# A change to a kernel

A Trainium2 kernel in raw Bass. Each change is traced through the code before it is run; then its result is given, and at the end why.

## The inputs

From the reference program:

~~~python
D_MODEL = 1024
BATCH = 1
SEQ = 512
DEPTH = 1
D_MIX = D_MODEL
HEAD_DIM = 64
D_ATTN = D_MIX // 2
N_HEADS = D_ATTN // HEAD_DIM
D_CONV = D_MIX - D_ATTN
D_IN = 3 * D_ATTN + 2 * D_CONV
CONV_WIDTH = 31
DILATED_BRANCHES = ((128, 1), (512, 4), (2048, 16))
ATTN_BLOCK = 128
N_GROUPS = 4
EXPERTS_PER_GROUP = 8
N_EXPERTS = N_GROUPS * EXPERTS_PER_GROUP
TOP_K_INNER = 2
D_EXPERT = D_MODEL // 2
MOE_BLOCK = 256
NORM_EPS = 1e-6
N_MOD = 6
CHUNK = 64
Q_BLOCK = 128
N_META = 16
SB_HEADS = 8
SB_HEAD_DIM = 64
GLA_HEADS = 4
GLA_HEAD_DK = 128
GLA_HEAD_DV = 256
GATE_RANK = 16
GATE_TAU = 16.0
D_FF = 2816
CONV_W = 3
N_BRANCHES = 2
EPS = 1e-6
SB_WIDTH = SB_HEADS * SB_HEAD_DIM
GLA_K_WIDTH = GLA_HEADS * GLA_HEAD_DK
GLA_V_WIDTH = GLA_HEADS * GLA_HEAD_DV
IN_WIDTHS = (SB_WIDTH, SB_WIDTH, SB_WIDTH, GLA_K_WIDTH, GLA_K_WIDTH, GLA_V_WIDTH, GLA_V_WIDTH, GATE_RANK, N_BRANCHES * D_MODEL)
_drawn_inputs = setup_inputs
def setup_inputs(seed=0):
    out = dict(first_inputs(seed))
    for name, value in second_inputs(seed + 1).items():
        if name != "x":
            out[name + "_2"] = value
    return out
def setup_inputs(seed=0):
    import zlib
    import numpy as np
    out = dict(_drawn_inputs(seed))
    spreads = {}
    factors = {'b_mod': 2.709,
     'g_norm1': 5.246,
     'conv_b': 8.0,
     'conv_ln_g': 7.401,
     'conv_ln_b': 7.242,
     'g_norm2': 3.135,
     'b_router_group': 8.0,
     'b_router_expert': 7.546,
     'gla_head_norm_2': 4.907,
     'norm_mix_post_2': 3.483,
     'norm_ffn_pre_2': 3.2,
     'conv_b_2': 5.098,
     'norm_ffn_post_2': 4.93}
    for name, (base, spread) in spreads.items():
        noise = np.random.default_rng([zlib.crc32(name.encode()), seed]).standard_normal(out[name].shape)
        drawn = base * np.exp(spread * noise) if base else spread * noise
        out[name] = __import__('jax').numpy.asarray(drawn.astype(out[name].dtype))
    for name, factor in factors.items():
        out[name] = (out[name] * factor).astype(out[name].dtype)
    return out
~~~

## The kernel

This version passes the check below. Parts that the changes do not touch are left out, as marked.

~~~python
import math
from contextlib import ExitStack
import concourse.bass as bass
from concourse import mybir
ALU = mybir.AluOpType
ACT = mybir.ActivationFunctionType
F32 = mybir.dt.float32
I32 = mybir.dt.int32
F32R = mybir.dt.float32r
U32 = mybir.dt.uint32
AX_X = mybir.AxisListType.X
P = 128
D = 1024
KT = D // P
SEQ = 512
TT = SEQ // P
META = 16
L2 = SEQ + META
HALF = L2 // 2
# ... lines 20 to 25 left out
CM = 512 // P
SLOPES = [2.0 ** (-8.0 * (h + 1) / HEADS) for h in range(HEADS)]
GROUPS, PER_GROUP, EXPERTS, FE = 4, 8, 32, 512
BR = 64
# ... lines 30 to 35 left out
GH, DK, DV = 4, 128, 256
LEVELS = 7
FF = 2816
FM = FF // P
# ... lines 40 to 50 left out
        dst = slot[:, 0:KT * width].rearrange("p (k n) -> p k n", k=KT)
        return dst, w[:, c0:c0 + width].rearrange("(k p) n -> p k n", p=P)
    return make
# ... lines 54 to 60 stand in the diff
            "y": nc.dram_tensor("expert_rows", (BLOCKS * BR, D), F32, kind="Internal").ap(),
        }
        place = [0]
        def region(n):
            place[0] += n
            assert place[0] <= fixed, place[0]
# ... lines 67 to 71 left out
        before = region(P)
# ... lines 73 to 76 left out
        convw2 = region(3 * FM)
        small = region(640)
        res = region(TT * D).rearrange("p (t n) -> p t n", t=TT)
        meta = region(D)
        gt2 = region(D)
        counter = [COMPUTE_SEMAPHORES.start]
        def semaphores(cx):
            def sem(name):
                counter[0] += 1
                return cx.enter_context(nc.semaphore(name, num=counter[0] - 1))
            return sem, lambda name: cx.enter_context(nc.semaphore(name))
# ... lines 88 to 96 left out
        g = dict(semaphores=semaphores, table_zeroed=table_zeroed, shift_in=shift_in, expert_arrived=expert_arrived,
                 nc=nc, a=a, psum=psum, dram=scratch, ring=ring, constants=constants, gt2=gt2, ident=ident, ones=ones, before=before,
                 upto=upto, future=future, cols1=cols1, convw=convw, convw2=convw2, small=small, res=res, meta=meta,
# ... lines 100 to 106 stand in the diff
                    g["hTP"], parts1.weights = hTP, weights1
                    input_projection(g)
            with nc.sbuf_tensor("attention_memory", [P, 16400], F32) as late:
# ... lines 110 to 114 left out
        parts_memory = ctx.enter_context(nc.sbuf_tensor("parts_memory", [P, tokens2 + weights2], F32R))
# ... lines 116 to 121 left out
        with nc.sbuf_tensor("combine_memory", [P, 5 * D], F32) as rows_memory:
            g["rows_memory"] = rows_memory
            experts(g)
        with nc.sbuf_tensor("linear_memory", [P, 14410], F32) as arena:
# ... lines 126 to 131 left out
        g["xP"] = ctx.enter_context(nc.sbuf_tensor("mix_parts", [P, 2, KT, L2], F32R))[:, :, :, :]
        g["arena"] = ctx.enter_context(nc.sbuf_tensor("mix_memory", [P, 5960], F32))
# ... lines 134 to 164 left out
class Mods:
# ... lines 166 to 169 left out
        self.rows = [flat[:, at + i * 2048:at + (i + 1) * 2048] for i in range(COLUMN_SLOTS)]
        self.w, self.arrived, self.column_arrived, self.read = g["a"]["w_mod"][0], arrived, column_arrived, {}
    def load_rows(self, sp, k):
        sp.dma_start(self.rows[k % COLUMN_SLOTS], self.w[k * P:(k + 1) * P, 0:2048]).then_inc(
# ... lines 174 to 177 left out
    def load(self, sp, c):
# ... lines 179 to 182 left out
        sp.dma_start(dst, src).then_inc(self.arrived[c % MOD_SLOTS], 16)
    def use(self, eng, c):
        eng.wait_ge(self.arrived[c % MOD_SLOTS], 16 * ((c - 4) // MOD_SLOTS + 1))
# ... lines 186 to 188 left out
def mod_step(g, dve, step, w, chunk, k):
    acc = g["modacc"][:, 512 * chunk:512 * chunk + 512]
    step(dve.scalar_tensor_tensor(out=acc, in0=w[:, k, :], scalar=g["csil"][:, k:k + 1], in1=acc,
                                  op0=ALU.mult, op1=ALU.add))
# ... lines 193 to 205 left out
def input_projection(g):
    nc, a, psum, arena = g["nc"], g["a"], g["psum"], g["arena"]
    mods, parts, small, hTP, res = g["mods"], g["parts1"], g["small"], g["hTP"], g["res"]
# ... lines 209 to 217 left out
    squares = arena[:, 10240:10240 + D]
# ... lines 219 to 232 left out
    ss, rstd = small[:, 8:12], small[:, 12:16]
# ... lines 234 to 240 left out
    with ExitStack() as cx:
# ... lines 242 to 250 left out
        ready, taken = sem("projection_in_psum"), sem("projection_taken")
# ... lines 252 to 337 left out
        def _(act):
            def normed_row(k):
# ... lines 340 to 343 left out
                act.activation(hTP[:, 0, k, :], psum[:, 4 + k % 4, :], ACT.Identity, bias=modc[:, k:k + 1],
                               scale=A[:, k:k + 1]).then_inc(h_high, 1)
# ... lines 346 to 501 left out
        last = pe.transpose(g["psum"][:, 4 + k % 4, t * P:(t + 1) * P], g["xn"][:, t, k * P:(k + 1) * P], g["ident"])
    return last
def idle_products(g, pe, bank, count):
    for _ in range(count):
# ... lines 506 to 515 left out
def attention_and_conv(g):
    nc, a, psum, arena = g["nc"], g["a"], g["psum"], g["arena"]
# ... lines 518 to 529 left out
    squares = flat[:, 10240:12288].rearrange("p (m n) -> p m n", m=CM)
# ... lines 531 to 538 left out
    with ExitStack() as cx:
# ... lines 540 to 546 left out
        mean_ps, cent, sq, var_ps = sem("mean_in_psum"), sem("centred"), sem("squared"), sem("variance_in_psum")
# ... lines 548 to 747 left out
def output_and_routing(g, sem, dma_sem):
    nc, a, psum, late, dram = g["nc"], g["a"], g["psum"], g["late"], g["dram"]
    mixA, y, modacc, res = g["mixA"], g["y"], g["modacc"], g["res"]
    ident, ones, small = g["ident"], g["ones"], g["small"]
    gt1, sh2, sc2 = (modacc[:, o:o + D] for o in (2048, 3072, 4096))
    g2, squares = modacc[:, 0:D], modacc[:, D:2 * D]
# ... lines 754 to 756 left out
    tmp = late[:, 2064:3088].rearrange("p (i n) -> p i n", i=2)
# ... lines 758 to 760 left out
    ss, rstd, eps_col = small[:, 8:12], small[:, 12:16], small[:, 56:57]
# ... lines 762 to 785 left out
    both, earlier, where = tiles(EXPERTS), tiles(EXPERTS), tiles(EXPERTS)
# ... lines 787 to 800 left out
    ready, taken = sem("mix_in_psum"), sem("mix_taken")
# ... lines 802 to 833 left out
    def route_pe(pe):
# ... lines 835 to 884 left out
        rows = lambda x: x.rearrange("p t n -> p (t n)")
# ... lines 886 to 893 left out
    def route_act(act):
        act.wait_ge(vr, 1)
        act.activation(deviation, variance, ACT.Sqrt).then_inc(rt, 1)
        for m in range(CM):
            act.wait_ge(z_ok, m + 1)
            act.activation(y[:, m, :], y[:, m, :], ACT.Silu, bias=col(g, "conv_ln_b")[:, m:m + 1],
                           scale=col(g, "conv_ln_g")[:, m:m + 1]).then_inc(conv_out, 1)
# ... lines 901 to 918 left out
        step = Steps(dve, dstep)
# ... lines 920 to 978 left out
        step(dve.scalar_tensor_tensor(out=sc2.rearrange("p (k n) -> p k n", k=KT), in0=sc2.rearrange("p (k n) -> p k n", k=KT),
                                      scalar=1.0, in1=strided(g2, KT), op0=ALU.add, op1=ALU.mult))
# ... lines 981 to 1025 left out
        step(dve.scalar_tensor_tensor(out=counted, in0=is_twin, scalar=-float(BR), in1=counts, op0=ALU.mult, op1=ALU.add))
# ... lines 1027 to 1030 left out
        step(dve.scalar_tensor_tensor(out=spot, in0=is_spot, scalar=twin[:, 0:1], in1=spot, op0=ALU.mult, op1=ALU.subtract))
        step(dve.tensor_tensor(spot, spot, iota[:, 0:EXPERTS], ALU.add))
        step(dve.scalar_tensor_tensor(out=sent, in0=spot, scalar=TWIN + 0.5, in1=spot, op0=ALU.is_ge, op1=ALU.add))
        step(dve.tensor_tensor(sent, sent, is_twin, ALU.add))
        step(dve.scalar_tensor_tensor(out=shift, in0=sent, scalar=-float(BR), in1=ends[:, 0:EXPERTS], op0=ALU.mult, op1=ALU.add))
        step(dve.tensor_scalar(shift, shift, float((FIRST_MORE - 1) * BR), None, ALU.add))
        step(dve.scalar_tensor_tensor(out=where, in0=by_tile(is_twin), scalar=-float(BR), in1=ranks, op0=ALU.mult, op1=ALU.add))
        step(dve.scalar_tensor_tensor(out=over, in0=where, scalar=BR - 0.5, in1=by_tile(shift), op0=ALU.is_ge, op1=ALU.mult))
        step(dve.tensor_tensor(where, over, where, ALU.add))
        step(dve.scalar_tensor_tensor(out=where, in0=by_tile(sent), scalar=float(BR), in1=where, op0=ALU.mult, op1=ALU.add))
# ... lines 1041 to 1046 left out
        step(dve.scalar_tensor_tensor(out=counted, in0=is_twin, scalar=surplus[:, 0:1], in1=counts, op0=ALU.mult, op1=ALU.subtract))
        step(dve.scalar_tensor_tensor(out=counted, in0=is_spot, scalar=surplus[:, 0:1], in1=counted, op0=ALU.mult, op1=ALU.subtract))
# ... lines 1049 to 1065 left out
        step = Steps(dve, late_step)
# ... lines 1067 to 1093 left out
def load_expert(g, sp, i, e=None):
# ... lines 1095 to 1101 left out
def experts(g):
    nc, psum, dram, late, arena = g["nc"], g["psum"], g["dram"], g["late"], g["arena"]
# ... lines 1104 to 1130 left out
    with ExitStack() as cx:
# ... lines 1132 to 1209 left out
        def _(pe):
# ... lines 1211 to 1243 left out
            def down(b, slot, arrived):
                pe.wait_ge(ht_ok, b + 1)
                wait(pe, y_sb, b)
                pe.wait_ge(w_in[slot], arrived)
                w = slots[slot].rearrange("p (k n) -> p k n", k=4)
                for q in range(4):
                    for h in range(2):
                        last = pe.matmul(psum[half(h), BY, :], hT[:, q * BR:(q + 1) * BR], w[:, q, 512 * h:512 * h + 512],
                                         start=(q == 0), stop=(q == 3))
                last.then_inc(w_read, 1)
# ... lines 1254 to 1358 left out
        def _(dve):
# ... lines 1360 to 1383 left out
            def take_y(b):
                dve.wait_ge(w_read, b * 3 + 3)
                j, stored = stored_before(b)
# ... lines 1387 to 1448 left out
    def __init__(self, g, chunks, pieces, arrived, high_ok, low_ok, raw_at=0):
        self.ring = g["ring"].rearrange("p s n -> p (s n)")[:, raw_at:raw_at + RAW_SLOTS * RAW]
        self.chunks, self.pieces, self.arrived = chunks, pieces, arrived
# ... lines 1452 to 1454 left out
        self.last = [max(p for p, piece in enumerate(pieces) if piece[0] == c) for c in range(len(chunks))]
# ... lines 1456 to 1476 left out
        c, cut, _, _, shape = self.pieces[p]
# ... lines 1478 to 1493 left out
        c, _, _, before, _ = self.pieces[p]
        act.wait_ge(self.arrived[c % RAW_SLOTS], 16 * (c // RAW_SLOTS + 1))
        if before in self.done:
# ... lines 1497 to 1505 left out
        _, out = self.views(p, 1)
# ... lines 1507 to 1519 left out
def later_weights(g):
# ... lines 1521 to 1523 left out
    def add(chunk, *cuts):
        chunks.append(chunk)
        for cut, k, where, before in cuts:
            pieces.append((len(chunks) - 1, cut, where, before, k))
# ... lines 1528 to 1561 left out
    rows = [cut_of(0, 2, 512), cut_of(2, 2, 512)]
# ... lines 1563 to 1584 left out
def three(pe, out, x, w, start, stop):
    pe.matmul(out, x(0), w(0), start=start, stop=False)
    pe.matmul(out, x(0), w(1), start=False, stop=False)
    return pe.matmul(out, x(1), w(0), start=False, stop=stop)
def turned(pe, out, w, x, lo, width, k_tiles=KT, m0=0):
    for k in range(k_tiles):
        last = three(pe, out, lambda part: w(part)[:, k, m0:m0 + P], lambda part: x(part)[:, k, lo:lo + width],
                     k == 0, k == k_tiles - 1)
# ... lines 1593 to 1601 left out
        last = pe.matmul(out[at:at + META, :], lead[:, k, :], w[:, k, :], start=(k < 4), stop=(k >= 4))
# ... lines 1603 to 1605 left out
        last = dve.tensor_tensor(dst, dst, src[LEAD_GROUP * i:LEAD_GROUP * i + META, :], ALU.add)
# ... lines 1607 to 1611 left out
def combine(g, sem, dma_sem):
    a, psum, rows_memory, dram = g["a"], g["psum"], g["rows_memory"], g["dram"]
    res, meta, ident, small = g["res"], g["meta"], g["ident"], g["small"]
# ... lines 1615 to 1618 left out
    squares, meta_squares = ring[:, 0:D], g["arena"][:, 4096:5120]
    hn = late[:, 2064:4112].rearrange("p (i n) -> p i n", i=2)
    gfin, gpre = late[:, 5136:6160], late[:, 6160:7184]
    ss, rstd, ss2, rstd2 = small[:, 8:12], small[:, 12:16], small[:, 16:21], small[:, 24:29]
# ... lines 1623 to 1669 left out
        step = Steps(dve, dstep)
        def add(t):
            dve.wait_ge(mixed_ps, t + 1)
            for half in range(2):
                c = slice(512 * half, 512 * half + 512)
                last = dve.tensor_tensor(res[:, t, c], res[:, t, c], psum[:, BANKS[t + 1] + half, :], ALU.add)
            last.then_inc(mixed, 1)
# ... lines 1677 to 1741 left out
    def finish_act(act):
# ... lines 1743 to 1746 left out
        def first_half(t):
# ... lines 1748 to 1750 left out
            act.activation(rstd[:, t:t + 1], ss[:, t:t + 1], ACT.Sqrt, bias=eps_col, scale=1.0 / D).then_inc(root, 1)
# ... lines 1752 to 1775 left out
    def finish_pe(pe, n):
# ... lines 1777 to 1779 left out
        def mix(t):
# ... lines 1781 to 1790 left out
            for half in range(2):
                rows = slice(BR * half, BR * half + BR)
# ... lines 1793 to 1824 left out
Z_AT = {3: 0, 2: 128, 1: 384, 0: 768}
Z_META = 1280
Z_ALL = Z_META + L2
K_ROWS, LATER_KEYS = META + 2 * P, META + 2 * P
def stick_breaking(g):
    nc, a, psum, arena, big = g["nc"], g["a"], g["psum"], g["arena"], g["big"]
# ... lines 1831 to 1853 left out
    with ExitStack() as cx:
        sem, dma_sem = g["semaphores"](cx)
        ready, taken, zeroed = sem("sb_projection_in_psum"), sem("sb_projection_taken"), sem("sb_pads_set")
# ... lines 1857 to 1859 left out
        r_ps, arg_ok, w_ok, pv_ps, pv_sb = sem("rest_in_psum"), sem("exponent_ready"), sem("stick_weights_ready"), sem("sb_out_in_psum"), sem("sb_out_ready")
# ... lines 1861 to 1867 left out
        def _(pe):
            for n in range(EARLY):
                pe.nop().then_inc(ready, 1)
            def project(n):
                first, m, i = outputs[n]
                w = parts.use(pe, first + m)
                if n >= 8:
                    pe.wait_ge(taken, n - 7)
# ... lines 1876 to 1879 left out
            def project_rows(r):
                c, t = row_outputs[r]
                n = len(outputs) + r
                pe.wait_ge(taken, n - 3)
# ... lines 1884 to 1892 left out
                cols = token_columns(t)
                for j in range(2):
                    w = parts.use(pe, V_AT + 2 * c + j)
                    for k in range(4):
                        last = three(pe, psum[:, row_bank(n), 0:256], lambda part: hnP[:, part, 4 * j + k, cols],
# ... lines 1898 to 1902 left out
            for n in range(EARLY, len(outputs)):
                project(n)
# ... lines 1905 to 1911 stand in the diff
                    parts.read_by(GQ_AT + h // 2, q_ps, h + 1)
            def scores(h):
                for n, (i, r, bank, at) in enumerate(PIECES):
                    row = slice(HD * r, HD * r + HD)
# ... lines 1916 to 1919 left out
                    elif i == "x":
# ... lines 1921 to 1926 left out
            def rest(h):
                s = sbuf[:, h % 2, :]
                pe.wait_ge(sp_ok, h + 1)
                for n, i in enumerate(RESTS):
# ... lines 1931 to 1935 left out
                    elif i == "x":
# ... lines 1937 to 1946 left out
            def values(h):
# ... lines 1948 to 1951 left out
                if h:
                    pe.wait_ge(pv_sb, 3 * h)
# ... lines 1954 to 1964 left out
            pe.wait_ge(taken, 16)
# ... lines 1966 to 1969 left out
            pe.wait_ge(taken, len(outputs) + len(row_outputs))
# ... lines 1971 to 1982 left out
        def _(act):
            def take_projection(n):
# ... lines 1985 to 1998 left out
                last.then_inc(taken, 1)
                if half == 1:
                    parts.high(act, first + m + W_SLOTS)
            def take_rows(r):
# ... lines 2003 to 2007 left out
                rows = P if t < TT else META
                act.activation(v[0:rows, t, c * 256:(c + 1) * 256], psum[0:rows, row_bank(n), 0:256], ACT.Copy).then_inc(taken, 1)
# ... lines 2010 to 2026 left out
            def take(h):
                lo = 64 * (h % 2)
                act.wait_ge(pv_ps, 3 * h + 2)
                act.activation(sbT[lo:lo + 64, h // 2, META:], psum[0:HD, 5, :], ACT.Copy).then_inc(pv_sb, 1)
                act.wait_ge(pv_ps, 3 * h + 3)
                act.wait_ge(q_ps, h + 1)
                act.activation(sbT[lo:lo + 64, h // 2, 0:META], psum[0:HD, 6, 0:META], ACT.Copy).then_inc(pv_sb, 1)
                act.activation(gq[:, h // 2, (h % 2) * HALF:(h % 2 + 1) * HALF], psum[:, 6, META:META + HALF], ACT.Copy,
                               scale=DK ** -0.5).then_inc(q_sb, 1)
# ... lines 2036 to 2057 left out
        def _(dve):
# ... lines 2059 to 2094 left out
            def exponent(h, n):
# ... lines 2096 to 2098 left out
                if i == "m":
                    rows, lo, w = META, Z_META, META
                elif i == "x":
                    rows, lo, w = META, Z_META + META, 512
                else:
                    rows, lo, w = P, Z_AT[i], (TT - i) * P
# ... lines 2105 to 2138 left out
def gated_linear(g):
    nc, a, psum, arena, big, small = g["nc"], g["a"], g["psum"], g["arena"], g["big"], g["small"]
    parts, hnP, ones, ident = g["parts"], g["hnP"], g["ones"], g["ident"]
    GW = GH * L2
# ... lines 2143 to 2164 left out
    squares = arena[:, o + GW:o + GW + DV]
    masks = g["gt2"][:, 0:LEVELS * P].rearrange("p (l n) -> p l n", l=LEVELS)
    xor = g["gt2"][:, LEVELS * P:LEVELS * P + P]
    rows = g["gt2"]
# ... lines 2169 to 2171 left out
    ss, rstd = small[:, 344:348], small[:, 348:352]
# ... lines 2173 to 2186 left out
    with ExitStack() as cx:
        sem, dma_sem = g["semaphores"](cx)
        ready, taken, small_in = sem("gla_projection_in_psum"), sem("gla_projection_taken"), dma_sem("gate_weights_loaded")
# ... lines 2190 to 2198 left out
        sq, var, root = sem("out_squares"), sem("out_variance"), sem("out_root")
# ... lines 2200 to 2212 left out
        def _(pe):
# ... lines 2214 to 2247 left out
            def value_rows(r):
# ... lines 2249 to 2257 left out
                cols = token_columns(t)
# ... lines 2259 to 2322 left out
        def _(act):
# ... lines 2324 to 2382 left out
            for c, (c0, n) in enumerate(span):
# ... lines 2384 to 2386 left out
                for h in range(GH):
                    if 4 * c + h:
                        act.wait_ge(sq, 4 * c + h)
                    act.activation(squares[0:n, :], psum[0:n, 1 + h // 2, (h % 2) * DV:(h % 2 + 1) * DV], ACT.Square,
                                   accum_out=ss[0:n, h:h + 1]).then_inc(sq, 1)
                act.wait_ge(var, c + 1)
                act.activation(rstd[0:n, :], rstd[0:n, :], ACT.Sqrt).then_inc(root, 1)
# ... lines 2394 to 2407 left out
        def _(dve):
# ... lines 2409 to 2415 left out
                step(dve.scalar_tensor_tensor(out=masks[:, l, :], in0=xor, scalar=1.0, in1=g["before"], op0=ALU.is_equal,
                                              op1=ALU.mult))
# ... lines 2418 to 2442 left out
            def add_lead(c):
                n = ROWS + row_outputs.index((c, TT))
                dve.wait_ge(taken, n + 1)
# ... lines 2446 to 2479 left out
            for c, (c0, n) in enumerate(span):
# ... lines 2481 to 2492 left out
                dve.wait_ge(sq, 4 * c + 4)
                if c:
                    dve.wait_ge(rows_act, c)
                dve.tensor_scalar(rstd[0:n, :], ss[0:n, :], 1.0 / DV, EPS, ALU.mult, ALU.add).then_inc(var, 1)
                dve.wait_ge(root, c + 1)
                dve.reciprocal(rstd[0:n, :], rstd[0:n, :]).then_inc(inverse, 1)
# ... lines 2499 to 2501 left out
                for h in range(GH - BY_ACT):
                    last = dve.tensor_scalar(rows[0:n, h * DV:(h + 1) * DV], psum[0:n, 1 + h // 2, (h % 2) * DV:(h % 2 + 1) * DV],
                                             rstd[0:n, h:h + 1], None, ALU.mult)
# ... lines 2505 to 2512 left out
class PostNorm:
    def __init__(self, g, sem, small_at, meta_first=False):
        self.g, s, self.meta_first = g, g["small"], meta_first
        self.parts = s[:, small_at:small_at + 10].rearrange("p (t n) -> p t n", n=2)
        self.ss, self.rstd = s[:, small_at + 10:small_at + 15], s[:, small_at + 15:small_at + 20]
        self.sq, self.var, self.root, self.added = sem("row_squares"), sem("row_variance"), sem("row_root"), sem("rows_added")
    def rows(self, t):
# ... lines 2520 to 2547 stand in the diff
def mix_and_project(g):
    nc, a, psum, arena, big, small = g["nc"], g["a"], g["psum"], g["arena"], g["big"], g["small"]
    parts, hnP, xP, ident, sbT, oT = g["parts"], g["hnP"], g["xP"], g["ident"], g["sbT"], g["oT"]
# ... lines 2551 to 2554 left out
    gpre = big[:, 7656:7656 + D]
    tmp = big[:, 8680:8680 + 2 * HALF].rearrange("p (i n) -> p i n", i=2)
    gain = g["gt2"]
    part, squares = arena[:, 0:D], arena[:, D:2 * D]
    hn = arena[:, 2 * D:4 * D].rearrange("p (i n) -> p i n", i=2)
    ss, rstd = small[:, 400:405], small[:, 405:410]
    BANKS = [0, 1, 2, 3]
    tokens, linear, stick = lambda i: hnP[:, i], lambda i: xP[:, i], lambda i: sbP[:, i]
    GR, GLA, SBG, GOUT, SBO, END = 0, 16, 32, 48, 64, 80
    EARLY = TT + 1
    half = lambda x, n: x[:, n // 2, UP_PARTS[n % 2][0]:sum(UP_PARTS[n % 2])]
    bank = lambda n: psum[:, BANKS[n % 4], 0:UP_PARTS[n % 2][1]]
    gate_of = lambda n: tmp[:, n % 2, 0:UP_PARTS[n % 2][1]]
    with ExitStack() as cx:
        sem, dma_sem = g["semaphores"](cx)
        loads = dma_sem("mix_gain_loaded")
        ready, gate_ok, taken = sem("mixing_in_psum"), sem("gate_ready"), sem("mixing_taken")
# ... lines 2572 to 2574 left out
        wo_ps = sem("wo_in_psum")
        sq2, var2, root2, hn_ok, hn_ps = (sem("h2_squares"), sem("h2_variance"), sem("h2_root"), sem("hn2_ready"),
                                          sem("hn2T_in_psum"))
# ... lines 2578 to 2584 stand in the diff
            n, c = (P, META + (t - 1) * P) if t else (HISTORY, META - HISTORY)
            return (xP[:, i, 4 * h:4 * h + 4, c:c + n],
                    psum[:, 4 + 2 * (t % 2) + h, :].rearrange("p (k n) -> p k n", k=4)[:, :, 0:n])
        @block.tensor
        def _(pe):
            def output(n, first, group, x, k_tiles=KT, tiles=1):
# ... lines 2591 to 2594 left out
                if before >= GOUT:
                    pe.wait_ge(taken, before - GOUT + 1)
                elif before >= EARLY:
# ... lines 2598 to 2605 left out
            for n in range(SBG, GOUT):
                output(n, MSB_AT, SBG, tokens)
            pe.wait_ge(o_low, 16)
            for n in range(GOUT, SBO):
                output(n, GOUT_AT, GOUT, linear)
# ... lines 2611 to 2617 stand in the diff
                for h in range(2):
                    if t >= 2:
                        pe.wait_ge(hn_low, 2 * (t - 2) + h + 1)
                    for k in range(4):
                        last = pe.transpose(psum[:, 4 + 2 * (t % 2) + h, k * P:k * P + n],
# ... lines 2623 to 2629 stand in the diff
                    if t == 0:
# ... lines 2631 to 2637 stand in the diff
                if t >= 2:
                    turn(t - 2)
            for p in range(WO_AT, UP_AT):
                parts.read_by(p, wo_ps, 9 + (p - WO_AT) // 4)
            turn(TT - 1)
            pe.wait_ge(hn_low, 6)
            pe.wait_ge(post.added, TT)
# ... lines 2645 to 2648 left out
            pe.wait_ge(post.added, TT + 1)
            turned(pe, psum[:, FFN_BANKS[3], 0:width], parts.use(pe, UP_AT + 2), linear, lo, width)
        @block.scalar
        def _(act):
# ... lines 2653 to 2656 left out
            def high_output(n):
                act.wait_ge(gated, n + 1)
                act.activation(half(xP[:, 0], n), half(oT, n), ACT.Copy).then_inc(o_high, 1)
# ... lines 2660 to 2683 left out
            for n in range(16):
                act.wait_ge(mixed, n + 1)
                act.activation(half(xP[:, 0], n), half(sg_gla, n), ACT.Copy).then_inc(m_high, 1)
# ... lines 2687 to 2691 left out
            def second_half(t):
                rows, n = post.rows(t)
                act.wait_ge(post.added, t + 1)
                act.wait_ge(post.sq, 2 * t + 2)
                if t:
                    act.wait_ge(sq2, t)
                act.activation(squares[0:n, :], rows, ACT.Square, accum_out=ss[0:n, t:t + 1]).then_inc(sq2, 1)
                act.wait_ge(var2, t + 1)
                act.activation(rstd[0:n, t:t + 1], ss[0:n, t:t + 1], ACT.Sqrt).then_inc(root2, 1)
            def take(t):
                for h in range(2):
                    act.wait_ge(hn_ps, 2 * t + h + 1)
                    out, src = place(0, t, h)
                    act.activation(out, src, ACT.Copy).then_inc(hn_high, 1)
            for t in range(TT + 2):
                if t <= TT:
# ... lines 2708 to 2714 stand in the diff
                    second_half(t)
                if t == TT - 1:
# ... lines 2717 to 2721 left out
        def _(dve):
            step = Steps(dve, dstep)
            def low_output(n):
                dve.wait_ge(o_high, n + 1)
                dve.tensor_tensor(half(xP[:, 1], n), half(oT, n), half(xP[:, 0], n).bitcast(F32), ALU.subtract).then_inc(o_low, 1)
# ... lines 2727 to 2740 left out
            for n in range(16):
                dve.wait_ge(gate_ok, GLA + n + 1)
                dve.wait_ge(ready, produced(GOUT + n))
                dve.tensor_tensor(half(sg_gla, n), half(sg_gla, n), bank(GOUT + n), ALU.mult).then_inc(taken, 1)
# ... lines 2745 to 2748 left out
            def low_mix(n):
                dve.wait_ge(m_high, n + 1)
                dve.tensor_tensor(half(xP[:, 1], n), half(sg_gla, n), half(xP[:, 0], n).bitcast(F32), ALU.subtract).then_inc(m_low, 1)
            for n in range(16):
                dve.wait_ge(gate_ok, SBG + n + 1)
                dve.wait_ge(ready, produced(SBO + n))
                dve.tensor_tensor(half(sg_sb, n), half(sg_sb, n), bank(SBO + n), ALU.mult).then_inc(taken, 1)
                dve.wait_ge(taken, 16 + n + 1)
# ... lines 2757 to 2766 left out
            def rows_out(t):
                rows, n = post.rows(t)
                dve.wait_ge(sq2, t + 1)
                dve.tensor_scalar(ss[0:n, t:t + 1], ss[0:n, t:t + 1], 1.0 / D, EPS, ALU.mult, ALU.add).then_inc(var2, 1)
                dve.wait_ge(root2, t + 1)
                step(dve.reciprocal(rstd[0:n, t:t + 1], rstd[0:n, t:t + 1]))
                if t >= 2:
                    dve.wait_ge(hn_ps, 2 * (t - 1))
                dve.scalar_tensor_tensor(out=hn[0:n, t % 2, :], in0=rows, scalar=rstd[0:n, t:t + 1], in1=gpre[0:n, :],
                                         op0=ALU.mult, op1=ALU.mult).then_inc(hn_ok, 1)
            def low_rows(t):
                for h in range(2):
                    dve.wait_ge(hn_high, 2 * t + h + 1)
                    out, src = place(1, t, h)
# ... lines 2781 to 2787 stand in the diff
                rows_out(t)
                if t == TT - 1:
# ... lines 2790 to 2795 left out
        def _(sp):
            sp.dma_start(gain, a["norm_mix_post_2"].to_broadcast([P, D])).then_inc(loads, 16)
            sp.dma_start(gpre, a["norm_ffn_pre_2"].to_broadcast([P, D])).then_inc(loads, 16)
# ... lines 2799 to 2801 left out
def feed_forward(g):
    nc, a, psum, arena, big, small = g["nc"], g["a"], g["psum"], g["arena"], g["big"], g["small"]
    parts, xP, res = g["parts"], g["xP"], g["res"]
    IN_BIG = 20
# ... lines 2806 to 2811 stand in the diff
    UP = SEQ + 2
    up = arena[:, 4 * D:4 * D + 2 * UP].rearrange("p (i n) -> p i n", i=2)
    tokens = lambda i: xP[:, i]
    BANKS = FFN_BANKS
    convw = lambda j, m: g["convw2"][:, j * FM + m:j * FM + m + 1]
    with ExitStack() as cx:
        sem, dma_sem = g["semaphores"](cx)
        loads, stored = dma_sem("ffn_gain_loaded"), dma_sem("output_stored")
        ready, taken, dstep = sem("ffn_in_psum"), sem("ffn_taken"), sem("ffn_dve_step")
        conv_ok, act_ok, prod_ok = sem("ffn_conv_ready"), sem("gelu_ready"), sem("product_ready")
        prod_high, prod_low = sem("product_high_parts"), sem("product_low_parts")
        down_read, acc = sem("down_pieces_read"), sem("down_in_psum")
        post = PostNorm(g, sem, 420)
        block = cx.enter_context(nc.Block())
        @block.tensor
        def _(pe):
            def bank(n):
                if n >= 6:
                    if n % 3 < 2:
                        pe.wait_ge(taken, 2 * ((n - 6) // 3) + n % 3 + 1)
                    else:
                        pe.wait_ge(prod_ok, (n - 6) // 3 + 1)
                return psum[:, BANKS[n % 6], :]
            for m in range(FM):
                w = parts.use(pe, UP_AT + 2 * m)
                for i, (lo, width) in enumerate(UP_PARTS):
# ... lines 2838 to 2840 left out
                    elif n != 3:
                        turned(pe, bank(n)[:, 0:width], w, tokens, lo, width).then_inc(ready, 1)
                parts.read_by(UP_AT + 2 * m, ready, 3 * m + 2)
                w = parts.use(pe, UP_AT + 2 * m + 1)
# ... lines 2845 to 2869 stand in the diff
                if m >= AHEAD:
                    act.wait_ge(down_read, m - AHEAD + 1)
                act.activation(prodP[:, m % AHEAD, 0, :], products[m], ACT.Copy).then_inc(prod_high, 1)
        def low_product(dve, m):
            if m < FM:
                dve.wait_ge(prod_high, m + 1)
                dve.tensor_tensor(prodP[:, m % AHEAD, 1, :], products[m], prodP[:, m % AHEAD, 0, :].bitcast(F32),
                                  ALU.subtract).then_inc(prod_low, 1)
        @block.scalar
        def _(act):
            for m in range(FM):
# ... lines 2881 to 2883 left out
                for i, (_, width) in enumerate(UP_PARTS):
                    act.wait_ge(ready, 3 * m + i + 1)
                    act.activation(up[:, m % 2, at:at + width], psum[:, BANKS[(3 * m + i) % 6], 0:width], ACT.Copy).then_inc(taken, 1)
# ... lines 2887 to 2893 left out
                if 2 <= m < AHEAD + 2:
                    high_product(act, m - 2)
            act.wait_ge(conv_ok, FM)
            act.activation(y[:, (FM - 1) % 2, :], y[:, (FM - 1) % 2, :], ACT.Gelu_apprx_tanh).then_inc(act_ok, 1)
            parts.high(act, UP_AT + 2 * FM + 3)
            for m in range(FM - W_SLOTS):
# ... lines 2900 to 2907 stand in the diff
            def conv(m):
                dve.wait_ge(taken, 2 * m + 2)
                src, dst = up[:, m % 2, :], y[:, m % 2, :]
                if m >= 2:
                    dve.wait_ge(prod_ok, m - 1)
# ... lines 2913 to 2916 left out
            def product(m):
                dve.wait_ge(act_ok, m + 1)
                dve.wait_ge(ready, 3 * m + 3)
                dve.tensor_tensor(products[m], y[:, m % 2, :], psum[:, BANKS[(3 * m + 2) % 6], :], ALU.mult).then_inc(prod_ok, 1)
            parts.low(dve, UP_AT + 3)
            for m in range(FM):
# ... lines 2923 to 2927 left out
                if 2 <= m < AHEAD + 2:
                    low_product(dve, m - 2)
            product(FM - 1)
            parts.low(dve, UP_AT + 2 * FM + 3)
            for m in range(FM - W_SLOTS):
                parts.low(dve, DOWN_AT + W_SLOTS + m)
                low_product(dve, AHEAD + m)
# ... lines 2935 to 2950 stand in the diff
        "g_final", "meta_tokens_2", "norm_mix_pre_2", "w_in_2", "w_gk_up_2", "b_gk_2", "gla_head_norm_2", "w_sb_out_2",
        "w_gla_out_2", "w_o_2", "norm_mix_post_2", "norm_ffn_pre_2", "w_ffn_up_2", "w_ffn_gate_2", "conv_w_2", "conv_b_2",
        "w_ffn_down_2", "norm_ffn_post_2"]
def kernel(**inputs):
# ... lines 2955 to 2964 left out
    out = nc.dram_tensor("out_0_dram", (1, SEQ, D), _mybir.dt.float32, kind="ExternalOutput").ap()
# ... lines 2966 to 2968 left out
~~~

## The check

Each version is built for the chip and then run in the instruction-level simulator with its race detector on. The run must end, and the outputs must be finite and agree with the reference within bounds. A version can fail by a data race, a semaphore race, a deadlock, NaN or inf, wrong values, a read of memory that it has not written, or a refusal by the build. The simulator fills memory that was never written with NaN and refuses most reads of bytes that still belong to an earlier tile.

## Change 1, to the kernel above

~~~diff
--- before.py
+++ after.py
@@ -54,7 +54,7 @@
 def build_program(nc, a, out):
     ctx = ExitStack()
     with ctx:
-        fixed = 24070
+        fixed = 24160
         fixed_mem = ctx.enter_context(nc.sbuf_tensor("fixed", [P, fixed], F32))
         psum = ctx.enter_context(nc.psum_tensor("psum", [P, 8, 512], F32))
         scratch = {
@@ -100,7 +100,7 @@
                  out=out, zero_issued=[0])
         g["mods"] = Mods(g, mod_arrived, column_arrived)
         g["parts1"] = parts1 = Parts(g, *first_weights(g), arrived1, high1, low1)
-        with nc.sbuf_tensor("first_block_memory", [P, 14576], F32) as arena:
+        with nc.sbuf_tensor("first_block_memory", [P, 14592], F32) as arena:
             g["arena"] = arena
             with nc.sbuf_tensor("token_parts1", [P, 2, KT, SEQ], F32R) as hTP:
                 with nc.sbuf_tensor("weight_parts1", [P, W_SLOTS, 2, PIECE2], F32R) as weights1:
@@ -1905,7 +1905,6 @@
             def linear_query(h):
                 w = parts.use(pe, GQ_AT + h // 2)
                 if h:
-                    pe.wait_ge(pv_sb, 3 * h)
                     pe.wait_ge(q_sb, h)
                 turned(pe, psum[:, 6, META:META + HALF], w, x, (h % 2) * HALF, HALF).then_inc(q_ps, 1)
                 if h % 2:
@@ -2520,28 +2519,34 @@
         if self.meta_first:
             return (self.g["res"][:, t - 1, :], P) if t else (self.g["meta"][0:HISTORY, :], HISTORY)
         return self.g["res"][:, t, :], P
-    def act(self, act, t, banks, squares):
+    def act(self, act, t, banks, squares, arrived=None):
         _, n = self.rows(t)
         for i, bank in enumerate(banks):
+            if arrived:
+                act.wait_ge(arrived, 2 * t + i + 1)
             if 2 * t + i:
                 act.wait_ge(self.sq, 2 * t + i)
             act.activation(squares[0:n, 0:512], self.g["psum"][0:n, bank, :], ACT.Square,
                            accum_out=self.parts[0:n, t, i:i + 1]).then_inc(self.sq, 1)
         act.wait_ge(self.var, t + 1)
         act.activation(self.rstd[0:n, t:t + 1], self.ss[0:n, t:t + 1], ACT.Sqrt).then_inc(self.root, 1)
-    def dve(self, dve, step, t, banks, gain, tmp):
-        rows, n = self.rows(t)
+    def gained(self, dve, step, t, banks, gain, tmp):
+        _, n = self.rows(t)
+        for i, bank in enumerate(banks):
+            c = slice(512 * i, 512 * i + 512)
+            step(dve.tensor_tensor(tmp[0:n, c], self.g["psum"][0:n, bank, :], gain[0:n, c], ALU.mult))
+    def scale(self, dve, step, t):
+        _, n = self.rows(t)
         rstd = self.rstd[0:n, t:t + 1]
         dve.wait_ge(self.sq, 2 * t + 2)
         step(dve.tensor_tensor(self.ss[0:n, t:t + 1], self.parts[0:n, t, 0:1], self.parts[0:n, t, 1:2], ALU.add))
         dve.tensor_scalar(self.ss[0:n, t:t + 1], self.ss[0:n, t:t + 1], 1.0 / D, EPS, ALU.mult, ALU.add).then_inc(self.var, 1)
         dve.wait_ge(self.root, t + 1)
         step(dve.reciprocal(rstd, rstd))
-        for i, bank in enumerate(banks):
-            c = slice(512 * i, 512 * i + 512)
-            step(dve.scalar_tensor_tensor(out=tmp[0:n, c], in0=self.g["psum"][0:n, bank, :], scalar=rstd, in1=gain[0:n, c],
-                                          op0=ALU.mult, op1=ALU.mult))
-        dve.tensor_tensor(rows, rows, tmp[0:n, 0:D], ALU.add).then_inc(self.added, 1)
+    def add(self, dve, t, tmp, c=slice(0, D)):
+        rows, n = self.rows(t)
+        dve.scalar_tensor_tensor(out=rows[:, c], in0=tmp[0:n, c], scalar=self.rstd[0:n, t:t + 1], in1=rows[:, c],
+                                 op0=ALU.mult, op1=ALU.add).then_inc(self.added, 1)
 FFN_BANKS = (2, 0, 3, 1, 4, 5)
 WO_ORDER = [(j, n) for n in range(2) for j in range(4)]
 WO_FIRST = [(0, 0), (1, 0), (2, 0), (0, 1), (3, 0), (1, 1), (2, 1), (3, 1)]
@@ -2578,7 +2583,7 @@
         hn_high, hn_low = sem("hn2T_high_ready"), sem("hn2T_low_ready")
         post = PostNorm(g, sem, 360, meta_first=True)
         block = cx.enter_context(nc.Block())
-        WB = [(0, 1), (2, 3)]
+        WB = [(4, 5), (2, 3), (0, 1), (2, 3), (0, 1)]
         def produced(n):
             return n + 1 - EARLY
         def place(i, t, h):
@@ -2611,7 +2616,6 @@
             pe.wait_ge(sb_low, 4)
             for n in range(SBO, END):
                 output(n, SBO_AT, SBO, stick, 4, 2)
-            pe.wait_ge(taken, END - GOUT)
             def turn(t):
                 n = P if t else HISTORY
                 pe.wait_ge(hn_ok, t + 1)
@@ -2623,7 +2627,9 @@
                                             hn[0:n, t % 2, (4 * h + k) * P:(4 * h + k + 1) * P], ident[0:n, 0:n])
                     last.then_inc(hn_ps, 1)
             for t in range(TT + 1):
-                if t >= 2:
+                if t == 1:
+                    pe.wait_ge(taken, END - GOUT)
+                if t >= 3:
                     pe.wait_ge(post.added, t - 1)
                 cols = token_columns(t - 1) if t else slice(META - HISTORY, META - HISTORY + P)
                 for j, n in WO_FIRST if t == 0 else WO_ORDER:
@@ -2631,7 +2637,7 @@
                         pe.wait_ge(m_low, 4 * j + 4)
                     w = parts.use(pe, WO_AT + 4 * n + j)
                     for k in range(2):
-                        last = three(pe, psum[:, WB[t % 2][n], :], lambda i: xP[:, i, 2 * j + k, cols],
+                        last = three(pe, psum[:, WB[t][n], :], lambda i: xP[:, i, 2 * j + k, cols],
                                      lambda i: w(i)[:, k, :], j + k == 0, j == 3 and k == 1)
                     if j == 3:
                         last.then_inc(wo_ps, 1)
@@ -2708,7 +2714,7 @@
                     act.wait_ge(wo_ps, 2 * t + 2)
                     if t:
                         act.wait_ge(sq2, t)
-                    post.act(act, t, WB[t % 2], squares)
+                    post.act(act, t, WB[t], squares)
                     if t == TT:
                         parts.high(act, UP_AT + 2)
                         parts.high(act, UP_AT + 3)
@@ -2781,7 +2787,10 @@
                     high, _ = place(0, t, h)
                     dve.tensor_tensor(out, src, high.bitcast(F32), ALU.subtract).then_inc(hn_low, 1)
             for t in range(TT + 1):
-                post.dve(dve, step, t, WB[t % 2], gain, part)
+                dve.wait_ge(wo_ps, 2 * t + 2)
+                post.gained(dve, step, t, WB[t], gain, part)
+                post.scale(dve, step, t)
+                post.add(dve, t, part)
                 dve.wait_ge(post.added, t + 1)
                 if t == TT:
                     parts.low(dve, UP_AT + 2)
@@ -2806,6 +2815,7 @@
     products = [big[:, 512 * m:512 * m + 512] for m in range(IN_BIG)]
     products += [g["gt2"][:, 512 * m:512 * m + 512] for m in range(FM - IN_BIG)]
     AHEAD = 8
+    TOGETHER = 3
     prodP = g["hnP"].rearrange("p i k n -> p (i k n)")[:, 0:AHEAD * 2 * SEQ].rearrange("p (s i n) -> p s i n", s=AHEAD, i=2)
     gain, part, squares = (arena[:, o:o + D] for o in (0, D, 2 * D))
     y = arena[:, 3 * D:4 * D].rearrange("p (i n) -> p i n", i=2)
@@ -2845,25 +2855,35 @@
                 c = slice(256 if m == 0 else 0, SEQ)
                 turned(pe, bank(3 * m + 2)[:, c], w, tokens, META + c.start, SEQ - c.start).then_inc(ready, 2 if m == 0 else 1)
                 parts.read_by(UP_AT + 2 * m + 1, ready, 3 * m + 3)
-            pe.wait_ge(prod_ok, FM)
-            def down(m, t):
+            def down(m, t, i):
                 w = parts.by_part(DOWN_AT + m)
-                for i in range(2):
-                    last = three(pe, psum[:, 2 * t + i, :], lambda part: prodP[:, m % AHEAD, part, t * P:(t + 1) * P],
-                                 lambda part: w(part)[:, 0, 512 * i:512 * i + 512], m == 0, m == FM - 1)
-                return last
-            for m in range(FM - 2):
+                return three(pe, psum[:, 2 * t + i, :], lambda part: prodP[:, m % AHEAD, part, t * P:(t + 1) * P],
+                             lambda part: w(part)[:, 0, 512 * i:512 * i + 512], m == 0, m == FM - 1)
+            def banks_free(t):
+                if t == 1:
+                    pe.wait_ge(taken, 2 * FM - 3)
+                    pe.wait_ge(prod_ok, FM - 1)
+                elif t == 0:
+                    pe.wait_ge(taken, 2 * FM - 1)
+                elif t == 2:
+                    pe.wait_ge(prod_ok, FM)
+            for m in range(FM - TOGETHER):
                 pe.wait_ge(prod_low, m + 1)
                 parts.use(pe, DOWN_AT + m)
-                for t in range(TT):
-                    last = down(m, t)
+                for t in (3, 1, 0, 2):
+                    if m == 0:
+                        banks_free(t)
+                    for i in range(2):
+                        last = down(m, t, i)
                 last.then_inc(down_read, 1)
                 parts.read_by(DOWN_AT + m, down_read, m + 1)
             pe.wait_ge(prod_low, FM)
             parts.use(pe, DOWN_AT + FM - 1)
             for t in range(TT):
-                down(FM - 2, t)
-                down(FM - 1, t).then_inc(acc, 1)
+                for i in range(2):
+                    for m in range(FM - TOGETHER, FM):
+                        last = down(m, t, i)
+                    last.then_inc(acc, 1)
         def high_product(act, m):
             if m < FM:
                 act.wait_ge(prod_ok, m + 1)
@@ -2900,8 +2920,7 @@
                 parts.high(act, DOWN_AT + W_SLOTS + m)
                 high_product(act, AHEAD + m)
             for t in range(TT):
-                act.wait_ge(acc, t + 1)
-                post.act(act, t, (2 * t, 2 * t + 1), squares)
+                post.act(act, t, (2 * t, 2 * t + 1), squares, acc)
         @block.vector
         def _(dve):
             step = Steps(dve, dstep)
@@ -2935,16 +2954,24 @@
             dve.wait_ge(loads, 16)
             for t in range(TT):
                 if t:
-                    dve.wait_ge(post.added, t)
-                post.dve(dve, step, t, (2 * t, 2 * t + 1), gain, part)
+                    dve.wait_ge(post.added, 2 * t)
+                for i in range(2):
+                    c = slice(512 * i, 512 * i + 512)
+                    dve.wait_ge(acc, 2 * t + i + 1)
+                    step(dve.tensor_tensor(part[:, c], psum[:, 2 * t + i, :], gain[:, c], ALU.mult))
+                post.scale(dve, step, t)
+                for i in range(2):
+                    post.add(dve, t, part, slice(512 * i, 512 * i + 512))
         @block.sync
         def _(sp):
             sp.dma_start(gain, a["norm_ffn_post_2"].to_broadcast([P, D])).then_inc(loads, 16)
             parts.load_until(sp, len(parts.chunks))
             for t in range(TT):
-                sp.wait_ge(post.added, t + 1)
-                sp.dma_start(g["out"][0, t * P:(t + 1) * P, :], res[:, t, :]).then_inc(stored, 16)
-            sp.wait_ge(stored, 16 * TT)
+                for i in range(2):
+                    c = slice(512 * i, 512 * i + 512)
+                    sp.wait_ge(post.added, 2 * t + i + 1)
+                    sp.dma_start(g["out"][0, t * P:(t + 1) * P, c], res[:, t, c]).then_inc(stored, 16)
+            sp.wait_ge(stored, 32 * TT)
     parts.new_phase()
 _INS = ["x", "c", "w_mod", "b_mod", "g_norm1", "w_in", "conv_w", "conv_b", "conv_ln_g", "conv_ln_b", "w_out", "g_norm2",
         "w_router_group", "b_router_group", "w_router_expert", "b_router_expert", "w_exp_gate", "w_exp_up", "w_exp_down",
~~~

### Trace

**Step 1. The hunks.**
- `fixed` goes from 24070 to 24160 words and `first_block_memory` from 14576 to 14592.
- `linear_query` loses `pe.wait_ge(pv_sb, 3 * h)` (PSUM bank 6).
- `PostNorm.act` gains `arrived`. `PostNorm.dve` becomes `gained`, `scale` and `add`, so the gain product comes before the rstd.
- Mix phase: `WB` has five entries. `taken, END - GOUT` moves to t == 1, and the `post.added` wait starts at t == 3. The vector queue gains `wo_ps, 2 * t + 2`.
- Feed-forward: `TOGETHER = 3`, `banks_free`, `acc` per half row tile, `post.added` twice per tile, and stores of 512 columns.

**Step 2. Space.** The growth is 90 * 4 = 360 bytes, plus 64 in the first block. `place` only needs to stay under a larger `fixed`. `W_SLOTS`, `PIECE2`, `tokens2` and `weights2` are left out, so no total can be formed.

**Step 3. `linear_query`.** Can PE overwrite bank 6 while scalar still reads columns 0:16? In `take(h-1)`, scalar issues the read of `psum[0:HD, 6, 0:META]`, then the read of `META:META + HALF` with `q_sb` on it. The Trainium skill's PSUM page makes the ScalarE queue strict FIFO, and the increment sits on the later engine instruction. For h = 1, `q_sb >= 1` therefore follows both reads. For h = 7, `q_sb >= 7` does the same. `values` keeps `pe.wait_ge(pv_sb, 3 * h)`. The third `pv_sb` increment per head is in lines left out. The two printed bank 6 readers are covered.

**Step 4. Mix banks.**
- t=0 uses 4,5. Outputs use only `BANKS = [0, 1, 2, 3]`, so leaving out the `taken` wait exposes nothing there. `turn(0)` writes 4,5 later, at t=2, after `hn_ok >= 1`. That follows vector's add(0), its gained(0) reads and its wait `sq >= 2`.
- t=1 uses 2,3 and waits `taken >= END - GOUT` = 32, so every output is drained. t=2 uses 0,1, covered by the same wait.
- t=3 uses 2,3 again with `post.added >= 2`: tile 1 is finished. t=4 uses 0,1 with `post.added >= 3`: tile 2 is finished.
- `turn(1)` uses 6,7; `turn(2)` returns to 4,5 with `hn_low >= 1` and 2. The last two WB pairs equal the old ones, so the early feed-forward product in `FFN_BANKS[3]` = 1 keeps its guard `post.added, TT + 1`.

`WO_FIRST` interleaves groups (j,0) and (j,1), which lie in banks 4 and 5, so neither start clears the other's bits. The xP operand is still gated by `m_low, 4 * j + 4`.

**Step 5. `gained` in the mix phase.** Its PSUM read no longer follows `sq`, so its arrival needs its own wait. `dve.wait_ge(wo_ps, 2 * t + 2)` gives it: 2 at t=0, 10 at t=4. `part` is rewritten only after `post.added, t + 1` of the previous trip. Operands are one PSUM and one SBUF tensor; `add` takes SBUF tensors and a [P,1] scalar, with in-place rows. All are legal.

Scalar and vector now both read banks `WB[t]` after the same `wo_ps`. At t=0, `Square` of bank 4 may run with the gain product of bank 4. The Trainium skill's PSUM page says that two engines on one bank and quadrant raise `PSUM_COLLISION`, reads against reads included. On silicon this is a real hazard. Is it one for the check? Both accesses are reads, neither changes a byte, and PE rewrites the bank only after both are waited for. No value depends on their order. Whether the detector reports read pairs is not printed, so this stays an open risk.

**Step 6. Feed-forward `banks_free`.** There are 66 outputs n = 0..65 over `FFN_BANKS = (2, 0, 3, 1, 4, 5)`.
- t=3: banks 6,7 have no user in this phase.
- t=1: bank 2 last holds n=60 (m=20, i=0), taken number 41 = 2*22-3. Bank 3 last holds n=62, `prod_ok` 21 = FM-1. Both are waited for.
- t=0: bank 0 last holds n=61, taken 42; bank 1 last holds n=63, taken 43 = 2*FM-1. Covered.
- t=2: bank 4 last holds n=64, taken 44; bank 5 last holds n=65, `prod_ok` 22. The wait is only for `prod_ok`, but product 21 waits `act_ok`, hence conv 21, which waits `taken, 2 * m + 2` = 44. Covered.

**Step 7. Products and slots.** The removed wait was `prod_ok, FM`. PE's operand is guarded by `prod_low, m + 1`, and `down(m, t, i)` accumulates from m=0 to 21 in one bank per (t, i). The loop covers m = 0..18, giving `down_read` 19. High product 21 needs `down_read >= 14`. Later weight pieces m = 0..FM-W_SLOTS-1 need earlier readers: the printed `parts.high` up to `UP_AT + 2 * FM + 3`, followed by `DOWN_AT + W_SLOTS`, implies four slots, so piece 21 needs `down_read >= 18`. No cycle appears. The last three products occupy slots 3, 4 and 5 of 8, all resident. `prod_low, FM` and the use of the last piece come before them; pieces are made in order.

**Step 8. Tail counts.** `acc` reaches 8; scalar waits 2t+i+1, as does vector. `post.added` rises twice per tile; reuse of `part` waits 2t: 2, 4, 6. Stores wait 2t+i+1 and read only the half just added. Eight stores give 128 = `32 * TT`, with only the full total waited for. `self.parts` holds two sums before `scale` waits `sq, 2 * t + 2`. Here too, scalar and vector both read bank 2t+i after the same `acc` value, as in step 5.

**Step 9. Numerics.** (psum * gain) * rstd + row replaces (psum * rstd) * gain + row: only fp32 rounding changes.

**Step 10. Weighing.** No write lacks an order and each count closes. The riskiest new access is vector's read of `WB[t]` or bank 2t+i beside scalar's `Square`. The data are closed by `wo_ps` or `acc` before it and `post.added` after it, but read against read in one bank stays unordered, a hazard on silicon. The forecast is a pass, with a bank conflict as the main alternative.

Verdict before the run: it passes the check (chance of passing: 66 in 100).

### Result

The version failed with a data race.

~~~text
PsumBankConflict: PSUM bank conflict (core 0): Activation READ(psum) and the earlier DVE READ(psum) both use PSUM bank 4, partitions 0-31, and nothing orders them: the earlier instruction is DVE instruction #1163 and engine Activation is only synchronized with DVE instructions through #1162.
Prior Instruction I-14059 : DVE TensorTensor wait:S[wo_in_psum]>=2 out=[dt.float32@mix_memory_set:[[5960, 2], [1, 512]]] in=[dt.float32@psum_set+2048:[[4096, 2], [1, 512]], dt.float32@fixed_set+23038:[[24160, 2], [1, 512]]] op=AluOpType.mult  update:S[mix_dve_step]++1
Current Instruction I-13649 : ACT Activation wait:S[wo_in_psum]>=2 out=[dt.float32@mix_memory_set+1024:[[5960, 2], [1, 512]], dt.float32@fixed_set+17638:[[24160, 2], [1, 1]]] in=[dt.float32@psum_set+2048:[[4096, 2], [1, 512]], 0, 1, 0] func=ActivationFunctionType.Square  update:S[row_squares]++1
~~~

## Trying a fix

Steps 5 and 8 found this hazard. In bank 4, DVE's gain product I-14059 and Activation's `Square` I-13649 both wait only for `wo_in_psum` >= 2. Each gain product must follow its own bank's `Square`, in `gained` and in the feed-forward loop alike.

~~~diff
--- before.py
+++ after.py
@@ -2535,4 +2535,5 @@
         for i, bank in enumerate(banks):
             c = slice(512 * i, 512 * i + 512)
+            dve.wait_ge(self.sq, 2 * t + i + 1)
             step(dve.tensor_tensor(tmp[0:n, c], self.g["psum"][0:n, bank, :], gain[0:n, c], ALU.mult))
     def scale(self, dve, step, t):
@@ -2959,4 +2960,5 @@
                     c = slice(512 * i, 512 * i + 512)
                     dve.wait_ge(acc, 2 * t + i + 1)
+                    dve.wait_ge(post.sq, 2 * t + i + 1)
                     step(dve.tensor_tensor(part[:, c], psum[:, 2 * t + i, :], gain[:, c], ALU.mult))
                 post.scale(dve, step, t)
~~~

`sq` rises once per bank, so count 2t+i+1 puts each gain product after that bank's `Square`. Scalar reaches both squares of tile t without needing that tile's `var`, so no cycle arises. The product still precedes the rstd. No space is added. The remaining risk is a later fault that the stop in the mix phase hid, in `banks_free` or the feed-forward tail, whose counts closed in the trace. Chance of passing: 88 in 100.

The patched version passed the check.

The run confirms that ordering both places is enough for the check; the feed-forward wait was not tested alone, and the patched version was not run on a chip. "must follow its own bank's `Square`" is too strong: either order of the two reads would do, if a semaphore fixed it. The patch cures the fault and gives up the unsafe overlap inside one bank. The `acc` wait before the product is now redundant.

## Why change 1 failed

The deciding rule is in the Trainium skill's PSUM page and in the message: two engines in one bank and quadrant must be ordered, read against read included. In the earlier kernel `dve.wait_ge(self.sq, 2 * t + 2)` stood before both PSUM reads in `PostNorm.dve`. A chip would be harmed when the reads overlap: that page measured `PSUM_COLLISION` and wrong data in colliding readers. This kernel on a chip was not run.

The trace in hindsight. Step 5 found the exact pair and then let it go: "neither changes a byte", "No value depends on their order". That assumed a race needs a write. The page that the step itself cited adds that colliding reads return wrong data, so values can depend on the timing. "Whether the detector reports read pairs is not printed" was no ground for a pass either: the check fails a version for a data race without limiting that to writes.

Step 8 met the same pattern in the feed-forward phase and passed it the same way; the patched version orders that place too. Step 10 then ranked an unordered pair below a pass.

The removed order was visible before the run: the wait on `self.sq` preceded the PSUM reads in the old `dve` and follows them in the new code. The recounts in steps 3, 4, 6 and 7 hold.

To carry over. When a change moves a PSUM read ahead of a semaphore wait, check every other engine that touches that bank and quadrant, readers included. Two engines' reads of one bank and quadrant, released by the same producer semaphore, are still a bank conflict unless semaphores order one after the other, directly or through other instructions.
